# A change to a kernel

A Trainium2 kernel in raw Bass for eight cores. Each change is traced through the code before it is run; then its result is given, and at the end why.

## The inputs

From the reference program:

~~~python
D_MODEL = 1024
BATCH = 16
SEQ = 2048
DEPTH = 2
EPS = 1e-6
POOL_WINDOWS = (2, 4, 8, 16)
POOL_GROUPS = 4
POOL_DH = D_MODEL // 8
POOL_WIDTH = POOL_GROUPS * POOL_DH
CONV_WIDTH = D_MODEL // 2
CONV_K = 3
AB_IN = POOL_WIDTH + 3 * CONV_WIDTH
AB_OUT = POOL_WIDTH + CONV_WIDTH
SGU_CHUNK = 128
SGU_GROUPS = 4
SGU_DH = D_MODEL // 8
SGU_WIDTH = SGU_GROUPS * SGU_DH
SB_HEADS = 8
SB_DH = 64
SB_WIDTH = SB_HEADS * SB_DH
SB_BLOCK = 128
CD_IN = 2 * SGU_WIDTH + 3 * SB_WIDTH
CD_OUT = SGU_WIDTH + SB_WIDTH
D_FF = 4 * D_MODEL
N_AB = (DEPTH + 1) // 2
N_CD = DEPTH // 2
kernel_name = 'hybrid_pool_conv_sgu_stickbreak_trunk'
def setup_inputs(seed: int = 0) -> dict:
    key = jax.random.key(seed)
    ks = jax.random.split(key, 20)
    nrm = jax.random.normal
    f32 = jnp.float32
    res_scale = 1.0 / math.sqrt(2 * DEPTH)
    return {
        'x': nrm(ks[0], (BATCH, SEQ, D_MODEL), f32),
        'mix_norm_g': 1.0 + 0.01 * nrm(ks[1], (DEPTH, D_MODEL), f32),
        'mlp_norm_g': 1.0 + 0.01 * nrm(ks[2], (DEPTH, D_MODEL), f32),
        'ab_w_in': nrm(ks[3], (N_AB, D_MODEL, AB_IN), f32) * D_MODEL ** -0.5,
        'pool_w': nrm(ks[4], (N_AB, POOL_GROUPS, POOL_DH, POOL_DH), f32) * POOL_DH ** -0.5,
        'pool_scale': 1.0 + 0.02 * nrm(ks[5], (N_AB, POOL_GROUPS, POOL_DH), f32),
        'conv_w': nrm(ks[6], (N_AB, CONV_K, CONV_WIDTH), f32) * CONV_K ** -0.5,
        'conv_b': 0.01 * nrm(ks[7], (N_AB, CONV_WIDTH), f32),
        'ab_w_out': nrm(ks[8], (N_AB, AB_OUT, D_MODEL), f32) * AB_OUT ** -0.5 * res_scale,
        'cd_w_in': nrm(ks[9], (N_CD, D_MODEL, CD_IN), f32) * D_MODEL ** -0.5,
        'sgu_norm_g': 1.0 + 0.01 * nrm(ks[10], (N_CD, SGU_WIDTH), f32),
        'sgu_norm_b': 0.01 * nrm(ks[11], (N_CD, SGU_WIDTH), f32),
        'sgu_w': nrm(ks[12], (N_CD, SGU_GROUPS, SGU_CHUNK, SGU_CHUNK), f32) * SGU_CHUNK ** -0.5,
        'sgu_b': 1.0 + 0.01 * nrm(ks[13], (N_CD, SGU_GROUPS, SGU_CHUNK), f32),
        'cd_w_out': nrm(ks[14], (N_CD, CD_OUT, D_MODEL), f32) * CD_OUT ** -0.5 * res_scale,
        'mlp_w1': nrm(ks[15], (DEPTH, D_MODEL, D_FF), f32) * D_MODEL ** -0.5,
        'mlp_w2': nrm(ks[16], (DEPTH, D_FF, D_MODEL), f32) * D_FF ** -0.5 * res_scale,
        'final_norm_g': 1.0 + 0.01 * nrm(ks[17], (D_MODEL,), f32),
    }
~~~

## The kernel

This version passes the check below. Parts that the changes do not touch are left out, as marked.

~~~python
import contextlib
import numpy as np
import concourse.bass as bass
import concourse.mybir as mybir
from concourse.bass_utils import run_bass_kernel_spmd
F32 = mybir.dt.float32
BF16 = mybir.dt.bfloat16
AF = mybir.ActivationFunctionType
ALU = mybir.AluOpType
AXX = mybir.AxisListType.X
NCORES = 8
SEQ = 2048
D = 1024
NSEQ = 2
EPS = 1e-6
NBLK = 172
RING = 16
NAT = 5
GATES = (3, 9, 11, 12, 13, 14, 14, 14)
XGATE = 5
CTAIL = 2.0 ** -70
OFLOOR = 2.0 ** -76
VCEIL = 3.9
MM = 0.2158
ZBANKS = (4, 5)
SIDE = 6
SEVEN = {"up": False, "down": True, "qk": True}
L0_STEPS = (("a", 0), ("xb", 0), ("gc", 0), ("a", 1), ("xb", 1), ("gc", 1), ("gb", 0), ("a", 2), ("xb", 2), ("gc", 2),
            ("gb", 1), ("a", 3), ("xb", 3), ("gc", 3), ("gb", 2), ("gb", 3))
POOL_LAG, POOL_STEP = 7.0, 2.2
GATE_LAG, GATE_STEP = 3.0, 2.4
AT_FROM, AT_UPTO = 24.0, (0.5, 0.6)
PV_LAG = 15.0
ATT_STEP = 12.0
OUT_LAG = 4.0
class Sig:
    def __init__(self, name, sem, step, table, final):
        self.name, self.sem, self.step, self.table, self.final = name, sem, step, table, final
        self.n = 0
    def up(self, *key):
        self.n += self.step
        if self.final:
            assert self.table[self.name, key] == self.n, (self.name, key)
        self.table[self.name, key] = self.n
        return self.sem, self.step
    def also(self, *key):
        self.table[self.name, key] = self.n
    def at(self, *key):
        if self.final:
            return self.table[self.name, key]
        return self.table.get((self.name, key), 0)
class Eng:
    def __init__(self, e):
        self.e = e
        self.met = {}
    def wait_ge(self, sig, *key):
        v = sig.at(*key)
        if v > self.met.get(sig.name, 0):
            self.met[sig.name] = v
            self.e.wait_ge(sig.sem, v)
def in_time(lines):
    due = []
    for i, g in enumerate(lines):
        t = next(g, None)
        if t is not None:
            due.append((t, i, g))
    while due:
        k = min(range(len(due)), key=lambda x: due[x][:2])
        t, i, g = due.pop(k)
        n = next(g, None)
        if n is not None:
            due.append((max(n, t), i, g))
def _blk(W, col0):
    return np.ascontiguousarray(
        W[:, col0:col0 + 128].reshape(8, 128, 128).transpose(1, 0, 2)).reshape(128, 1024)
def _mov(W, col0):
    return np.ascontiguousarray(
        W[:, col0:col0 + 512].reshape(8, 128, 512).transpose(1, 0, 2)).reshape(128, 4096)
L0_ORDER = [o for i in range(4) for o in (4 + i, 12 + i, 3 - i, 8 + i)]
B_OUT0, B_MLP0, B_U, B_QK, B_OUT1, B_MLP1 = 16, 24, 88, 92, 100, 108
def _prep_weights(inp):
    blocks = []
    w = inp["ab_w_in"][0]
    for oc in L0_ORDER:
        blocks.append(_blk(w, oc * 128))
    w = inp["ab_w_out"][0]
    for c in range(8):
        blocks.append(_blk(w, c * 128))
    def mlp_blocks(l):
        w1 = inp["mlp_w1"][l]
        w2 = inp["mlp_w2"][l]
        for q in range(4):
            for j in range(8):
                blocks.append(_blk(w1, (q * 8 + j) * 128))
            for c in range(8):
                blocks.append(_blk(w2[q * 1024:(q + 1) * 1024], c * 128))
    mlp_blocks(0)
    w = inp["cd_w_in"][0]
    for g in range(4):
        blocks.append(_blk(w, g * 128))
    for a in range(4):
        blocks.append(_blk(w, 1024 + a * 128))
        blocks.append(_blk(w, 1536 + a * 128))
    wo = inp["cd_w_out"][0]
    for c in range(8):
        blocks.append(_blk(wo, c * 128))
    mlp_blocks(1)
    wblk = np.ascontiguousarray(np.stack(blocks, 0)).astype(np.float32, copy=False)
    wmov = np.ascontiguousarray(np.stack([_mov(w, 512), _mov(w, 2048)], 0))
    j = np.arange(128)[:, None]
    k = np.arange(128)[None, :]
    wT = inp["sgu_w"][0].transpose(2, 0, 1).reshape(128, 512)
    tril = np.tile((j <= k).astype(np.float32), (1, 4))
    sg = np.concatenate([wT, tril], axis=1).astype(np.float32)
    return dict(wblk=wblk, wmov=wmov, sg=sg)
def _prep_new(inp):
    def col(v, n):
        return v.reshape(n, 128).T
    cf = np.zeros((128, 144), np.float32)
    for i, v in enumerate((inp["mix_norm_g"][0], inp["mlp_norm_g"][0], inp["mix_norm_g"][1], inp["mlp_norm_g"][1],
                           inp["final_norm_g"])):
        cf[:, i * 8:i * 8 + 8] = col(v, 8)
    cf[:, 40:44] = inp["pool_scale"][0].T
    cf[:, 44:56] = inp["conv_w"][0].reshape(3, 4, 128).transpose(2, 0, 1).reshape(128, 12)
    cf[:, 56:60] = col(inp["conv_b"][0], 4)
    cf[:, 60] = EPS
    cf[:, 61:65] = col(inp["sgu_norm_g"][0], 4)
    cf[:, 65:69] = col(inp["sgu_norm_b"][0], 4)
    cf[:, 69] = -0.5
    for g, wdw in enumerate((2, 4, 8, 16)):
        cf[:, 80 + g * 16:96 + g * 16] = 1.0 / np.minimum(np.arange(16) + 1, wdw)
    bsb = np.ascontiguousarray(np.broadcast_to(inp["sgu_b"][0].reshape(1, 512), (128, 512))).astype(np.float32)
    floor = np.zeros((128, 2, 256), np.float32)
    q = np.arange(128)[:, None]
    k = np.arange(128)[None, :]
    floor[:, :, 128:] = (k >= q).astype(np.float32)[:, None, :]
    cb = np.concatenate([inp["pool_w"][0].transpose(1, 0, 2).reshape(128, 512), floor.reshape(128, 512)],
                        axis=1).astype(np.float32)
    return dict(ncf=cf, bsb=bsb, ncb=cb)
class Stage:
    def __init__(self, kind, s, p, l=0, part=0):
        self.kind, self.s, self.p, self.l, self.part = kind, s, p, l, part
# ... lines 143 to 151 left out
        self.off = {}
        self.seven = False
    def end(self, *tag):
        return self.at[tag][1]
    def last(self):
        return self.steps[-1][0]
# ... lines 158 to 173 left out
GROUP = (1, 2, 5, 6, 3, 7, 4)
def weight_set(st):
    return (st.kind, st.l, st.part)
ORDER = (("l0", 0, 0, 0), ("out", 0, 0, 0), ("l0", 1, 0, 0),
# ... lines 178 to 183 left out
MAIN = (0, 1, 2, 3, 7)
POOL_BANKS = (SIDE, 4)
class Plan:
# ... lines 187 to 212 left out
    def get(self, kind, s, p, l=0, part=0):
        return self.by[kind, s, p, l, part]
    def chunks(self, p, i):
        return ((p - 2) * 8 + i) // 2 + 1
    def fill(self, st):
# ... lines 218 to 223 left out
        elif st.kind == "up":
            st.seven = later and SEVEN["up"]
            if st.seven:
                steps += [(x, 4) for x in seven_order(8, True)]
            else:
                steps += [((j, t), 8) for j in range(16) for t in range(2)]
        elif st.kind == "down":
            st.seven = later and SEVEN["down"]
            if st.seven:
                steps += [(x, 8) for x in seven_order(4, False)]
            else:
                steps += [((c, t), 16) for c in range(8) for t in range(2)]
        elif st.kind == "l1":
            st.seven = later and SEVEN["qk"]
            steps += [(("v", n), 8) for n in range(8)]
            if st.seven:
                steps += [(x, 4) for x in seven_order(4, True)]
            else:
                steps += [((what, a, t), 8) for a in range(4) for what in "qk" for t in range(2)]
            steps += [(("sv", n), 8) for n in range(8)]
            steps += [(("u", g, t), 8) for g in range(4) for t in range(2)]
# ... lines 245 to 248 left out
        A, B, C = (old[0], old[3]), (old[1], old[4]), (old[2], old[2])
        if st.kind == "down":
            A, B, C = (old[0], old[0]), (old[1], old[3]), (old[2], old[4])
        for tag, m in steps:
# ... lines 253 to 261 left out
            if tag == ("v", 7):
                A, B, C = (old[0], old[3]), (old[1], old[4]), (old[2], old[5])
    def blocks(self, st):
# ... lines 265 to 280 left out
        else:
            out += [((what, a), 2, B_QK + 2 * a + k) for a in range(4) for k, what in enumerate("qk")]
        out += [(("sv", j), 2, ("m", 0, j)) for j in range(4)]
        return out + [(("u", g), 2, B_U + g) for g in range(4)]
# ... lines 285 to 301 left out
def later_stage(plan, st):
    return plan.by[st.kind, 1, 0, st.l, st.part]
class Kernel:
    def __init__(self, table, freed, stored, final):
        nc = self.nc = bass.Bass("TRN2", target_bir_lowering=False)
        self.table, self.final = table, final
        self.freed_then, self.stored_then = freed, stored
# ... lines 309 to 327 left out
        self.psum = [nc.alloc_psum_tensor("ps%d" % i, [128, 1024], F32) for i in range(4)]
# ... lines 329 to 336 left out
    def sb(self, name, shape, dt, at=None):
        n = 1
        for s in shape[1:]:
            n *= s
        size = (n * (2 if dt == BF16 else 4) + 31) // 32 * 32
        if at is None:
            at = self.off
            self.off += size
            assert self.off <= 229344, (name, self.off)
        self.addr[name] = at
        return self.nc.alloc_sbuf_tensor_at(name, list(shape), dt, offset=at)
# ... lines 348 to 414 left out
    def signals(self):
        st, nc = self.stack, self.nc
        def sig(name, step=1):
            x = self.sigs[name] = Sig(name, st.enter_context(nc.semaphore(name)), step, self.table, self.final)
            return x
        self.mm, self.sm = sig("mm"), sig("sm")
        self.ae, self.an = sig("ae"), sig("an")
        self.de, self.dt, self.dw, self.dn, self.da = sig("de"), sig("dt"), sig("dw"), sig("dn"), sig("da")
# ... lines 423 to 436 left out
        self.go = st.enter_context(nc.semaphore("go"))
    def bank(self, i):
        return self.psum[i // 2][:, (i % 2) * 512:(i % 2) * 512 + 512]
    def slot(self, pos):
        return self.ring[:, pos % RING, :]
    def slots(self, pos, n):
        return self.ring[:, pos % RING:pos % RING + n, :].rearrange("p a b -> p (a b)")
    def weight(self, pos, k):
        return self.ring[:, (pos + k // 4) % RING, (k % 4) * 128:(k % 4) * 128 + 128]
    def done_with(self, pos, n, t, sig, *key):
        for x in range(pos, pos + n):
            self.freed.setdefault(x, []).append((t, sig.name, key))
    def landed(self, e, pos, n=1):
        for i in dict.fromkeys(self.plan.piece_at[x] for x in range(pos, pos + n)):
            e.wait_ge(self.rg[self.plan.pieces[i][0] % RING], i)
    def operand(self, st):
        return self.mx[st.s if st.l == 0 else 0] if st.kind == "out" else self.xn[st.s]
    def sums(self, st):
        if st.kind == "down":
            lo, hi = self.hid
            a, b, d = self.tok[st.l, st.s, st.part]
            return {1: lambda i: lo[:, 0, i, :], 2: lambda i: hi[:, 0, i, :], 3: lambda i: hi[:, 1, i, :],
                    5: lambda i: a[:, i, :], 6: lambda i: b[:, i, :], 4: lambda i: d[:, i, :],
                    7: lambda i: lo[:, 1, i, :]}
        x, T = self.xn[st.s], self.TT
        t3 = self.hid[0][:, 0, 0:4, :] if st.kind == "l1" else x[:, 1, 0:4, :]
        return {1: lambda i: x[:, 0, i, :], 2: lambda i: x[:, 0, 4 + i, :], 3: lambda i: x[:, 1, 4 + i, :],
                5: lambda i: T[:, 0, i, :], 6: lambda i: T[:, 1, i, :], 4: lambda i: T[:, 2, i, :],
                7: lambda i: t3[:, i, :]}
# ... lines 466 to 496 left out
    def tail(self, s, p, which):
        return which == "fin" and s == 1 and p % 2 == 1
    def piecewise(self, s, p, which):
        return self.tail(s, p, which) or (s, p, which) == (0, 0, "in")
    def pool_time(self, s, p, g):
        i = 3 - g
        st = self.plan.get("l0", s, p)
        return st.end("a", i, 1) + POOL_LAG + POOL_STEP * g
    def gate_time(self, s, p, t, g):
        return self.plan.get("l1", s, p).t1 + GATE_LAG + (t * 4 + g) * GATE_STEP
    def unit_time(self, s, p, u):
        l, o = (0, 1) if s == 0 else (1, 0)
        a, b = self.plan.get("up", o, p, l, 0), self.plan.get("down" if s == 0 else "up", o, p, l, 1)
        t0, t1 = a.t0 + AT_FROM, b.t0 + (b.t1 - b.t0) * AT_UPTO[s]
        return t0 + (t1 - t0) * u / 32
    def steps_all(self, s, p):
        t = self.plan.get("att", s, p).t0
        n = 0
        for u in range(32):
            a, i = u // 8, u % 8
            for k in range(self.plan.chunks(p, i)):
                yield n, u, a, i, k, (p - 2) * 8 + i - 1 - 2 * k, t
                n += 1
                t += ATT_STEP
    def setup_time(self):
        return self.plan.get("l0", 1, 0).t0 + 10.0
    def over(self, e, kind, s, p, l=0, part=0):
        st = self.plan.get(kind, s, p, l, part)
        e.wait_ge(self.mm, st.key, st.last())
# ... lines 526 to 575 left out
    def mix0_room(self, e, s, p, l):
        if l == 0:
            if p > 0:
                self.over(e, "down", 1, p - 1, 1, 1)
        elif s == 0:
            self.over(e, "out", 0, p, 0)
            self.over(e, "down", 0, p, 0, 1)
            if p == 0:
                self.stores_over(e, 0)
        else:
            self.over(e, "out", 0, p, 1)
    def mix1_room(self, e, s, p, l):
        if l == 0:
            if p > 0:
                self.over(e, "down", 1, p - 1, 1, 1)
        elif s == 0:
            self.over(e, "out", 1, p, 0)
        else:
            self.att_over(e, 0, p)
    def att_over(self, e, s, p):
        if p < 2:
            e.wait_ge(self.sm, "z", s, p, 31)
            e.wait_ge(self.sm, "pv", s, p, 31)
        else:
            e.wait_ge(self.sm, "pva", s, p, 31)
        if p == 0:
            e.wait_ge(self.kv[0], "Ks", s)
            e.wait_ge(self.kv[1], "Vs", s)
        if p == 2:
            e.wait_ge(self.ka[0], "Ks", s)
            e.wait_ge(self.ka[1], "Vs", s)
    def scratch_over(self, e, s, p):
        if p < 2:
            for u in range(32 - NAT, 32):
                e.wait_ge(self.at_[u % NAT], s, p, u)
            e.wait_ge(self.da, "om", s, p, 3, 1)
            e.wait_ge(self.pa, "fl", s, p, 31)
        else:
            e.wait_ge(self.sm, "pva", s, p, 31)
    def xn_room(self, e, s, p, which):
# ... lines 616 to 620 left out
        elif which == "m0":
            self.over(e, "l0", s, p)
            if s == 1:
                self.over(e, "down", 0, p, 0, 1)
                if p == 0:
                    self.stores_over(e, 0)
        elif which == "in1":
            self.over(e, "up", s, p, 0, 1)
# ... lines 629 to 635 left out
        else:
            self.over(e, "up", s, p, 1, 1)
            self.over(e, "down", 0, p, 1, 1)
            if p == 0:
                self.stores_over(e, 1)
    def sent(self, e, s, p, t, c):
        e.wait_ge(self.tl[c] if self.tail(s, p, "fin") else self.ol[s][t * 4 + c % 4], s, p, t, c)
    def tok_room(self, e, st):
# ... lines 644 to 655 left out
        else:
            self.over(e, "out", 1, p, 1)
            self.over(e, "down", 0, p, 1, 1)
            if p == 0:
                self.stores_over(e, 1)
    def stores_over(self, e, l):
        self.sums_over(e, self.plan.get("down", 0, 0, l, 1))
    def sums_over(self, e, st):
        if later_stage(self.plan, st).seven:
            for i in range(3):
                e.wait_ge(self.cst[st.kind][i], "end", st.key)
    def hid_done(self, e, up, j, t):
        if up.seven and t == 1 and j % 2 == 1:
            e.wait_ge(self.de, "up", up.key, j, 1)
        else:
            e.wait_ge(self.ae, "up", up.key, j, t)
    def hid_half(self, e, up, half, t):
        j = 8 * half + 7
        self.hid_done(e, up, j, t)
        self.hid_done(e, up, j - 1, t)
    def hid_time(self, up, j, t):
        if up.seven:
            return up.end(j // 2, {(0, 0): 2, (0, 1): 3, (1, 0): 4, (1, 1): 7}[j % 2, t]) + 1.8
        return up.end(j, t) + 1.6
    def added(self, e, st, t, c):
        if st.seven:
            g, x = c // 2, c % 2
            e.wait_ge(self.de, "add", st.key, (g, {(0, 0): 2, (0, 1): 4, (1, 0): 3, (1, 1): 7}[t, x]))
        else:
            e.wait_ge(self.de, "add", st.key, (c, t))
    def h_final(self, e, s, p, which, t, c):
        if which == "in":
            e.wait_ge(self.xl[s][t][c >> s], p)
        elif which in ("m0", "m1"):
            self.added(e, self.plan.get("out", s, p, int(which[1])), t, c)
        else:
            self.added(e, self.plan.get("down", s, p, 0 if which == "in1" else 1, 1), t, c)
    def qk_done(self, e, s, p, a, which, t):
        st = self.plan.get("l1", s, p)
        if st.seven and which == 1 and t == 1:
            e.wait_ge(self.de, "d7", st.key, a)
        else:
            e.wait_ge(self.ae, "qk", s, p, a, which, t)
    def mixed(self, e, st, t):
        s, p = st.s, st.p
        if st.l == 0:
            e.wait_ge(self.ae, "pl", s, p, 0, t)
            e.wait_ge(self.de, "gb", s, p, 3, t)
        else:
            e.wait_ge(self.da, "gt", s, p, t, 3)
            if p < 2:
                e.wait_ge(self.da, "av", s, p, 3, t)
            else:
                e.wait_ge(self.da, "ava", s, p, 3, t)
    def pe_program(self, pe, units):
        lines = [self.pe_main(pe, units)]
# ... lines 712 to 722 left out
    def bank_free(self, pe, b):
        for sig, key in self.free.get(b, ()):
            pe.wait_ge(sig, *key)
# ... lines 726 to 739 left out
    def rows8(self, pe, st, tag, pos, x, t, last=None):
        self.landed(pe, pos, 2)
        b = st.bank[tag]
        self.bank_free(pe, b)
        out = self.bank(b)
        for k in range(8):
            if k == 7 and last:
                pe.wait_ge(*last)
            i = pe.e.matmul(out, lhsT=self.weight(pos, k), rhs=x[:, t, k, :], start=(k == 0), stop=(k == 7))
        i.then_inc(*self.mm.up(st.key, tag))
        if t == 1:
            self.done_with(pos, 2, st.at[tag][1], self.mm, st.key, tag)
# ... lines 752 to 785 left out
    def pe_up(self, pe, st):
        x = self.xn[st.s]
        for tag, m in st.steps:
            j, t = tag
            yield st.at[tag][0]
            pe.wait_ge(self.dn, "ap", st.s, st.p, "m%d" % st.l, t, 7)
            self.rows8(pe, st, tag, st.pos + st.off[j], x, t)
            self.free[st.bank[tag]] = [(self.ae, ("up", st.key, j, t))]
    def pe_up7(self, pe, st):
        yield from self.pe_seven(pe, st, 8, "m%d" % st.l, st.l, lambda g, t, j: ("up", st.key, 2 * g + j, t))
    def pe_seven(self, pe, st, groups, which, sums, final):
        s, p = st.s, st.p
        ops = self.sums(st)
        for g, prod in seven_order(groups, True):
            tag = (g, prod)
            yield st.at[tag][0]
# ... lines 802 to 826 left out
            for i in range(4):
                ins = pe.e.matmul(out, lhsT=self.weight(pos, i), rhs=ops[prod](i), start=(prod in (1, 5) and i == 0),
                                  stop=(i == 3), skip_group_check=True)
            ins.then_inc(*self.mm.up(st.key, tag))
            self.done_with(pos, 1, st.at[tag][1], self.mm, st.key, tag)
# ... lines 832 to 838 left out
        up = self.plan.get("up", st.s, st.p, st.l, st.part)
# ... lines 840 to 856 left out
    def pe_down7(self, pe, st):
        up = self.plan.get("up", st.s, st.p, st.l, st.part)
        ops = self.sums(st)
        for g, prod in seven_order(4, False):
            tag = (g, prod)
            yield st.at[tag][0]
# ... lines 863 to 888 left out
            for i in range(8):
                ins = pe.e.matmul(out, lhsT=self.weight(pos, i), rhs=ops[prod](i), start=(prod in (1, 5) and i == 0),
                                  stop=(i == 7), skip_group_check=True)
            ins.then_inc(*self.mm.up(st.key, tag))
            self.done_with(pos, 2, st.at[tag][1], self.mm, st.key, tag)
            if prod in (2, 3, 4):
                self.free[b] = [(self.de, ("add", st.key, tag))]
    def pe_l1(self, pe, st):
        s, p = st.s, st.p
        x = self.xn[s]
        for tag, m in st.steps:
# ... lines 900 to 917 left out
            elif what in ("q", "k", "u"):
# ... lines 919 to 921 left out
                self.free[st.bank[tag]] = [(self.ae, ("u", s, p, a, t) if what == "u" else
                                            ("qk", s, p, a, "qk".index(what), t))]
            elif tag == (0, 1):
                yield from self.pe_seven(pe, st, 4, "in1", 2, lambda g, t, j: ("qk", s, p, g, j, t))
    def pe_norm(self, pe, s, p, which, start, length):
        x = self.xn[s]
        L = length / 2
        if self.piecewise(s, p, which):
            for t, c, due, n in self.chunk_times(s, p, which, start, L):
# ... lines 931 to 936 left out
                i = pe.e.matmul(self.bank(b), lhsT=self.ones[:], rhs=x[:, t, c, :], start=(n == 0), stop=(n == 7),
                                skip_group_check=True)
                if n == 7:
                    i.then_inc(*self.sm.up("ss", s, p, which, t))
                    self.free[b] = [(self.an, ("ln", s, p, which, t))]
            return
        for t in range(2):
            yield start + (t + 0.45) * L
            pe.wait_ge(self.dn, "sum", s, p, which, t)
            self.bank_free(pe, SIDE)
            i = pe.e.matmul(self.bank(SIDE), lhsT=self.ones[:], rhs=x[:, t, 0, :], start=True, stop=True)
            i.then_inc(*self.sm.up("ss", s, p, which, t))
            self.free[SIDE] = [(self.an, ("ln", s, p, which, t))]
# ... lines 950 to 963 left out
    def pe_pool(self, pe, s, p):
        for g in (3, 2, 1, 0):
            for t in range(2):
                yield self.pool_time(s, p, g) + 0.3 * t
                pe.wait_ge(self.cl[1], "pool")
                pe.wait_ge(self.de, "pb", s, p, g)
                b = POOL_BANKS[t]
                self.bank_free(pe, b)
                i = pe.e.matmul(self.bank(b), lhsT=self.cb[:, g * 128:(g + 1) * 128],
                                rhs=self.pb[:, t * 512:(t + 1) * 512], start=True, stop=True)
                i.then_inc(*self.sm.up("pl", s, p, g, t))
                self.free[b] = [(self.ae, ("pl", s, p, g, t))]
    def pe_gates(self, pe, s, p):
        for t in range(2):
            for g in range(4):
# ... lines 979 to 983 left out
                for n in range(4):
                    i = pe.e.matmul(b[:, n * 128:(n + 1) * 128], lhsT=self.vnb[:, t * 4 + n, g * 128:(g + 1) * 128],
                                    rhs=self.wmt[:, g * 128:(g + 1) * 128], start=True, stop=True, skip_group_check=True)
                i.then_inc(*self.sm.up("gt", s, p, t, g))
                self.free[SIDE] = [(self.da, ("gt", s, p, t, g))]
    def pe_scores(self, pe, s, p):
        mx = self.mx[0]
        for u in range(32):
# ... lines 992 to 1003 left out
            if p == 1 and i == 0:
                pe.wait_ge(self.kv[2], "Kh", s)
                for hh in range(2):
                    hp = slice(hh * 64, hh * 64 + 64)
                    pe.e.matmul(self.bank(ZBANKS[hh])[:, 0:128], lhsT=mx[hp, t, 4 + a, qb * 128:(qb + 1) * 128],
                                rhs=self.Kh[hp, a, :], start=True, stop=True, skip_group_check=True)
            for hh in range(2):
                hp = slice(hh * 64, hh * 64 + 64)
                ins = pe.e.matmul(self.bank(ZBANKS[hh])[:, 256 - w:256], lhsT=mx[hp, t, 4 + a, qb * 128:(qb + 1) * 128],
                                  rhs=self.K[hp, a, m0 * 128:m0 * 128 + w], start=True, stop=True, skip_group_check=True)
            ins.then_inc(*self.sm.up("z", s, p, u))
            for z in ZBANKS:
                self.free[z] = [(self.an, ("keep", s, p, u))]
    def pe_values(self, pe, s, p):
        b = self.bank(SIDE)
        for u in range(32):
# ... lines 1020 to 1031 left out
            for n, (j, k) in enumerate(blocks):
                for hh in range(2):
                    vc = slice(a * 128 + hh * 64, a * 128 + hh * 64 + 64)
                    v = self.V[:, k - p * 8, vc] if k >= p * 8 else self.Vh[:, vc]
                    ins = pe.e.matmul(b[hh * 64:hh * 64 + 64, qb * 128:(qb + 1) * 128], lhsT=v,
                                      rhs=self.AT[u % NAT][:, hh * 2 + j, :], start=(n == 0), stop=(n == len(blocks) - 1),
                                      skip_group_check=True)
            ins.then_inc(*self.sm.up("pv", s, p, u))
            self.free[SIDE] = [(self.da, ("av", s, p, a, t))]
    def pe_attend(self, pe, s, p):
        mx = self.mx[0]
        b = self.bank(SIDE)
        for n, u, a, i, k, lo, due in self.steps_all(s, p):
# ... lines 1045 to 1058 left out
            for x in (0, 1):
# ... lines 1060 to 1062 left out
                for hh in range(2):
                    hp = slice(hh * 64, hh * 64 + 64)
                    ins = pe.e.matmul(self.bank(ZBANKS[hh])[:, x * 128:x * 128 + 128],
                                      lhsT=mx[hp, t, 4 + a, qb * 128:(qb + 1) * 128],
                                      rhs=keys[hp, a, m * 128:m * 128 + 128], start=True, stop=True, skip_group_check=True)
            ins.then_inc(*self.sm.up("za", s, p, n))
            for z in ZBANKS:
# ... lines 1070 to 1073 left out
                self.bank_free(pe, SIDE)
            first, last = k == 0, k == self.plan.chunks(p, i) - 1
            for x in (1, 0):
                if lo + x < 0:
                    continue
                end = last and (x == 0 or lo < 0)
                vals, m = (self.V, lo + x - base) if lo + x >= base else (self.Vp, lo + x)
                for hh in range(2):
                    vc = slice(a * 128 + hh * 64, a * 128 + hh * 64 + 64)
                    ins = pe.e.matmul(b[hh * 64:hh * 64 + 64, qb * 128:(qb + 1) * 128], lhsT=vals[:, m, vc],
                                      rhs=self.AT[n % 2][:, hh * 2 + x, :], start=(first and x == 1), stop=end,
                                      skip_group_check=True)
            if last:
                ins.then_inc(*self.sm.up("pva", s, p, u))
            else:
                ins.then_inc(*self.sm.up("pvn", s, p, n))
            self.free[SIDE] = [(self.da, ("ava", s, p, a, t))]
    def pe_checks(self, pe):
        st = self.plan.get("l1", 0, 0)
        yield self.setup_time()
        pe.wait_ge(self.dn, "wmt")
        self.bank_free(pe, SIDE)
        i = pe.e.matmul(self.bank(SIDE), lhsT=self.ones[:], rhs=self.wmt[:], start=True, stop=True)
        i.then_inc(*self.sm.up("wsum"))
        self.free[SIDE] = [(self.dn, ("R",))]
        yield st.t0 + 18.0
        self.bank_free(pe, SIDE)
        for k in range(8):
            pe.wait_ge(self.an, "vsq", k)
            i = pe.e.matmul(self.bank(SIDE), lhsT=self.ones[:], rhs=self.vsq[:, k, :], start=(k == 0), stop=(k == 7))
        i.then_inc(*self.sm.up("vsum"))
        self.free[SIDE] = [(self.dn, ("vmax",))]
        yield 1e9
        pe.wait_ge(self.dn, "bad")
        self.bank_free(pe, SIDE)
        i = pe.e.matmul(self.bank(SIDE)[:, 0:1], lhsT=self.ones[:], rhs=self.fl3[:, 0:1], start=True, stop=True)
        i.then_inc(*self.sm.up("bad"))
    def act_program(self, act, units):
        lines = [self.act_main(act, units)]
        lines += [self.act_norm(act, *x) for x in self.norms(units)]
        for s in range(2):
            for p in units:
                lines += [self.act_conv(act, s, p), self.act_pool(act, s, p)]
                if p < 2:
                    lines += [self.act_keep(act, s, p), self.act_squares(act, s, p)]
                else:
                    lines.append(self.act_attend(act, s, p))
        lines += [self.act_out(act, *x) for x in self.norms(units) if self.tail(*x[:3])]
        if 0 in units:
            lines.append(self.act_bound(act))
        in_time(lines)
    def copy(self, act, out, b, func=AF.Copy):
        return act.e.activation(out=out, in_=self.bank(b), func=func)
    def act_main(self, act, units):
        for st in self.plan.stages:
            if st.p not in units:
                continue
            if st.kind == "l0":
                yield from self.act_l0(act, st)
            elif st.kind == "up":
                yield from (self.act_up7(act, st) if st.seven else self.act_up(act, st))
            elif st.kind == "down" and st.seven:
                yield from self.act_down7(act, st)
            elif st.kind == "l1":
                yield from self.act_l1(act, st)
    def act_l0(self, act, st):
        s, p = st.s, st.p
        for tag, m in st.steps:
            what, i, t = tag
            if what not in ("xb", "a"):
                continue
            yield st.end(*tag) + 0.2
            act.wait_ge(self.mm, st.key, tag)
            self.conv_room(act, s, p, i, what)
            c = t * 512
            out = self.XB[:, c:c + 512] if what == "xb" else self.PA[:, 16 + c:528 + c]
            self.copy(act, out, st.bank[tag]).then_inc(*self.ae.up(what, s, p, i, t))
    def act_conv(self, act, s, p):
        for i in range(4):
            st = self.plan.get("l0", s, p)
            yield st.end("gc", i, 1) + 1.2
            act.wait_ge(self.cl[4], "cf")
            act.wait_ge(self.de, "gc", s, p, i, 1)
            self.conv_room(act, s, p, i, "y")
            act.e.activation(out=self.Y[i % 2][:], in_=self.PR[:, 2:1026], func=AF.Identity, scale=self.cf[:, 52 + i:53 + i],
                             bias=self.cf[:, 56 + i:57 + i]).then_inc(*self.ae.up("y", s, p, i))
    def act_pool(self, act, s, p):
        mx = self.mx[s]
        for g in (3, 2, 1, 0):
            for t in range(2):
                yield self.pool_time(s, p, g) + 0.3 * t + 0.4
                act.wait_ge(self.sm, "pl", s, p, g, t)
                (self.mix0_room if s == 0 else self.mix1_room)(act, s, p, 0)
                act.e.activation(out=mx[:, t, g, :], in_=self.bank(POOL_BANKS[t]), func=AF.Copy,
                                 scale=self.cf[:, 40 + g:41 + g]).then_inc(*self.ae.up("pl", s, p, g, t))
    def square_relu(self, act, st, b, j, t):
        act.e.activation(out=self.bank(b), in_=self.bank(b), func=AF.Relu).then_inc(*self.ae.up("relu", st.key, j, t))
        act.wait_ge(self.ae, "relu", st.key, j, t)
        act.e.activation(out=self.hid[j // 8][:, t, j % 8, :], in_=self.bank(b),
                         func=AF.Square).then_inc(*self.ae.up("up", st.key, j, t))
    def act_up(self, act, st):
        for tag, m in st.steps:
            j, t = tag
            yield st.end(*tag) + 0.2
            act.wait_ge(self.mm, st.key, tag)
            self.hid_room(act, st, j)
            self.square_relu(act, st, st.bank[tag], j, t)
    def cs_room(self, e, st):
        s, p, l = st.s, st.p, st.l
        if (l, s) == (0, 0):
            self.over(e, "out", 0, p, 0)
        elif (l, s) == (1, 1):
            self.over(e, "out", 1, p, 1)
            self.over(e, "down", 0, p, 1, 1)
            self.att_over(e, 1, p)
        else:
            self.over(e, "l1", 1 - s, p)
    def act_up7(self, act, st):
        c = self.cs[st.l, st.s]
        for tag, m in st.steps:
            g, prod = tag
            if prod in (6, 7):
                continue
            yield st.end(*tag) + 0.2
            act.wait_ge(self.mm, st.key, tag)
            b = st.bank[tag]
            if prod == 1:
                for sig, key in self.onto[st.key, g]:
                    act.wait_ge(sig, *key)
                self.copy(act, self.bank(st.bank[g, 6]), b).then_inc(*self.ae.up("f1", st.key, g))
            elif prod == 5:
                if g < 2:
                    self.cs_room(act, st)
                    if st.part == 1:
                        act.wait_ge(self.de, "up", self.plan.get("up", st.s, st.p, st.l, 0).key, 15, 1)
                else:
                    act.wait_ge(self.de, "up", st.key, 2 * g - 3, 1)
                self.copy(act, c[g % 2][:], b).then_inc(*self.ae.up("f5", st.key, g))
            else:
                j, t = {2: (0, 0), 3: (0, 1), 4: (1, 0)}[prod]
                j += 2 * g
                self.hid_room(act, st, j)
                self.square_relu(act, st, b, j, t)
    def act_down7(self, act, st):
        for g in range(4):
            yield st.end(g, 1) + 0.2
            act.wait_ge(self.mm, st.key, (g, 1))
            for sig, key in self.onto[st.key, g]:
                act.wait_ge(sig, *key)
            self.copy(act, self.bank(st.bank[g, 6]), st.bank[g, 1]).then_inc(*self.ae.up("f1", st.key, g))
    def qk_out(self, a, j, t):
        return self.mx[0][:, t, 4 + a, :] if j == 0 else self.K[:, a, t * 512:(t + 1) * 512]
    def act_l1(self, act, st):
        s, p = st.s, st.p
        for tag, m in st.steps:
            what = tag[0]
            if what == "v":
                continue
            if what in ("q", "k"):
                a, t = tag[1:]
                yield st.end(*tag) + 0.2
                act.wait_ge(self.mm, st.key, tag)
                self.mix0_room(act, s, p, 1)
                self.mix1_room(act, s, p, 1)
                j = "qk".index(what)
                self.copy(act, self.qk_out(a, j, t), st.bank[tag]).then_inc(*self.ae.up("qk", s, p, a, j, t))
            elif what == "sv":
                yield st.end(*tag) + 0.2
                act.wait_ge(self.mm, st.key, tag)
                b = st.bank[tag]
                self.copy(act, self.bank(b), b, AF.Gelu).then_inc(*self.ae.up("sg", s, p, tag[1]))
            elif what == "u":
                g, t = tag[1:]
                yield st.end(*tag) + 0.2
                act.wait_ge(self.mm, st.key, tag)
                self.mix0_room(act, s, p, 1)
                self.copy(act, self.mx[0][:, t, g, :], st.bank[tag], AF.Gelu).then_inc(*self.ae.up("u", s, p, g, t))
            else:
                g, prod = tag
                if prod in (6, 7):
                    continue
                yield st.end(*tag) + 0.2
                act.wait_ge(self.mm, st.key, tag)
                b = st.bank[tag]
                if prod == 1:
                    for sig, key in self.onto[st.key, g]:
                        act.wait_ge(sig, *key)
                    self.copy(act, self.bank(st.bank[g, 6]), b).then_inc(*self.ae.up("f1", st.key, g))
                elif prod == 5:
                    if g < 2:
                        self.over(act, "down", 1 - s if s == 1 else 0, p, 0, 1)
                    else:
                        act.wait_ge(self.de, "d7", st.key, g - 2)
                    self.copy(act, self.cq[g % 2][:], b).then_inc(*self.ae.up("f5", st.key, g))
                else:
                    self.mix0_room(act, s, p, 1)
                    self.mix1_room(act, s, p, 1)
                    j, t = {2: (0, 0), 3: (0, 1), 4: (1, 0)}[prod]
                    self.copy(act, self.qk_out(g, j, t), b).then_inc(*self.ae.up("qk", s, p, g, j, t))
    def act_norm(self, act, s, p, which, start, length):
        h, x = self.h[s], self.xn[s]
        L = length / 2
        if self.piecewise(s, p, which):
            last = which == "fin"
            order = self.chunk_times(s, p, which, start, L)
            for t, c, due, n in order:
                yield due
                self.h_final(act, s, p, which, t, c)
                self.xn_room(act, s, p, which)
                act.e.activation(out=x[:, t, c, :], in_=h[:, t, c, :],
                                 func=AF.Square).then_inc(*self.an.up("sq", s, p, which, t, c))
                if last:
                    act.wait_ge(self.an, "sq", s, p, which, t, c)
                    act.e.activation(out=h[:, t, c, :], in_=h[:, t, c, :], func=AF.Copy,
                                     scale=self.cf[:, 32 + c:33 + c]).then_inc(*self.an.up("scaled", s, p, t, c))
                if n == 7:
                    yield due + 2.2
                    self.act_rstd(act, s, p, which, t, (SIDE, 4)[t])
            return
        for t in range(2):
            for q in range(2):
                yield start + (t + 0.14 * q) * L
                for c in range(4 * q, 4 * q + 4):
                    self.h_final(act, s, p, which, t, c)
                self.xn_room(act, s, p, which)
                r = slice(q * 4, q * 4 + 4)
                act.e.activation(out=x[:, t, r, :], in_=h[:, t, r, :],
                                 func=AF.Square).then_inc(*self.an.up("sq", s, p, which, t, q))
            yield start + (t + 0.5) * L
            self.act_rstd(act, s, p, which, t, SIDE)
    def act_out(self, act, s, p, which, start, length):
        for t, _, due, n in self.chunk_times(s, p, which, start, length / 2):
            for c in range(1, 8, 2):
                if n == 7:
                    yield due + 4.5 + 0.1 * c
                    self.send(act, s, p, t, c)
    def act_rstd(self, act, s, p, which, t, b):
        m = self.ms[t]
        act.wait_ge(self.cl[4], "cf")
        act.wait_ge(self.sm, "ss", s, p, which, t)
        if t in self.ms_user:
            act.wait_ge(self.dn, *self.ms_user[t])
        self.ms_user[t] = ("ap", s, p, which, t, 7)
        act.e.activation(out=m[:], in_=self.bank(b), func=AF.Ln, scale=1.0 / D,
                         bias=self.cf[:, 60:61]).then_inc(*self.an.up("ln", s, p, which, t))
        act.wait_ge(self.an, "ln", s, p, which, t)
        act.e.activation(out=m[:], in_=m[:], func=AF.Exp, scale=-0.5).then_inc(*self.an.up("rs", s, p, which, t))
# ... lines 1321 to 1333 left out
    def act_squares(self, act, s, p):
        for a in range(4):
            for t in range(2):
                yield self.unit_time(s, p, a * 8 + t * 4 + 3) + PV_LAG + 1.5
                act.wait_ge(self.da, "av", s, p, a, t)
                if a > 0:
                    act.wait_ge(self.da, "om", s, p, a - 1, t)
                else:
                    self.over(act, "l1", s, p)
                q0 = 256 if p == 0 and t == 0 else 0
                act.e.activation(out=self.sq[s][t][:, q0:512], in_=self.mx[0][:, t, 4 + a, q0:512],
                                 func=AF.Square).then_inc(*self.an.up("osq", s, p, a, t))
# ... lines 1346 to 1358 left out
    def act_bound(self, act):
        st = self.plan.get("l1", 0, 0)
        for k in range(8):
            yield st.t0 + 4.0 + k
            self.landed(act, st.pos + k)
            act.wait_ge(self.dn, "wmt")
            self.over(act, "up", 0, 0, 0, 1)
            self.sums_over(act, self.plan.get("up", 0, 0, 0, 1))
            act.e.activation(out=self.vsq[:, k, :], in_=self.slot(st.pos + k),
                             func=AF.Square).then_inc(*self.an.up("vsq", k))
            self.done_with(st.pos + k, 1, st.t0 + 6.0 + k, self.an, "vsq", k)
# ... lines 1370 to 1392 left out
    def plus(self, dve, out, b, other):
        return dve.e.tensor_tensor(out=out, in0=self.bank(b), in1=other, op=ALU.add)
# ... lines 1395 to 1428 left out
    def dve_conv(self, dve, s, p):
        for i in range(4):
# ... lines 1431 to 1435 left out
            Y = self.Y[i % 2]
# ... lines 1437 to 1459 left out
    def back(self, e, st, t, c):
        if st.kind == "out" and st.l == 1 and (t, c // 4) != (0, 0):
            e.wait_ge(self.hl[t * 2 + c // 4 - 1], st.s, st.p)
    def dve_add(self, dve, st):
        h = self.h[st.s]
        for tag, m in st.steps:
            c, t = tag
            yield st.end(*tag) + (OUT_LAG if st.kind == "out" else 0.2)
            dve.wait_ge(self.mm, st.key, tag)
            self.back(dve, st, t, c)
            self.plus(dve, h[:, t, c, :], st.bank[tag], h[:, t, c, :]).then_inc(*self.de.up("add", st.key, tag))
    def dve_add7(self, dve, st):
        h = self.h[st.s]
        to = {5: (1, 1), 6: (1, 0), 2: (0, 0), 3: (1, 0), 7: (1, 1), 4: (0, 1)}
# ... lines 1474 to 1549 left out
    def st6_room(self, e, s, p):
        if s == 1 or p > 0:
            e.wait_ge(self.de, "sv", 1 - s, p if s == 1 else p - 1, 7)
    def vnb_room(self, e, s, p):
        self.over(e, "down", 1 - s if s == 1 else 0, p, 0, 1)
# ... lines 1555 to 1570 left out
    def dve_norm(self, dve, s, p, which, start, length):
        h, x = self.h[s], self.xn[s]
        col = {"in": 0, "m0": 8, "in1": 16, "m1": 24, "fin": 32}[which]
        L = length / 2
# ... lines 1575 to 1654 left out
        up = self.plan.get("up", st.s, st.p, st.l, st.part)
        lo, hi = self.hid
        a, b, d = self.tok[st.l, st.s, st.part]
        after = self.plan.get("out", 1, st.p, 1).t0 + 2.0 if (st.l, st.s, st.part) == (1, 0, 1) else 0.0
# ... lines 1659 to 1738 left out
    def dve_attend(self, dve, s, p):
# ... lines 1740 to 1746 left out
        for n, u, a, i, k, lo, due in self.steps_all(s, p):
# ... lines 1748 to 1778 left out
            if i % 4 == 3 and k == self.plan.chunks(p, i) - 1:
                yield due + 0.85 * ATT_STEP
                dve.wait_ge(self.sm, "pva", s, p, u)
                dve.e.tensor_copy(out=self.mx[0][:, i // 4, 4 + a, :],
                                  in_=self.bank(SIDE)).then_inc(*self.da.up("ava", s, p, a, i // 4))
    def dve_setup(self, dve):
        yield -100.0
# ... lines 1786 to 1830 left out
    def checked(self, p, u):
        return p * 8 + u % 8 > 1
    def flag_count(self):
        return 2 * sum(self.checked(p, u) for s in range(2) for p in range(2) for u in range(32))
    def on_pool(self, st):
        return st.l == 1 and st.kind == "down"
# ... lines 1837 to 1896 left out
    def pool_program(self, pool, units):
        lines = [self.pool_ring(pool, units)]
        for s in range(2):
            for p in units:
                lines += [self.pool_conv(pool, s, p), self.pool_windows(pool, s, p), self.pool_pow(pool, s, p),
                          self.pool_attention(pool, s, p)]
        if 0 in units:
            lines.append(self.pool_setup(pool))
            for st in self.plan.stages:
                if st.first and st.kind == "down" and self.on_pool(st):
                    lines.append(self.weight_sums(pool, st))
        in_time(lines)
# ... lines 1909 to 1951 left out
    def pool_windows(self, pool, s, p):
        for g in (3, 2, 1, 0):
            i = 3 - g
            st = self.plan.get("l0", s, p)
            PA = self.PA
# ... lines 1957 to 1980 left out
    def pool_pow(self, pool, s, p):
        st = self.plan.get("l1", s, p)
        for n in range(8):
            yield st.end("sv", n) + 2.3
            pool.wait_ge(self.cl[4], "cf")
            pool.wait_ge(self.de, "var", s, p, n)
            q = self.st6[:, n, 7:8]
            pool.e.tensor_tensor(out=q, in0=q, in1=self.cf[:, 69:70], op=ALU.pow).then_inc(*self.pa.up("pow", s, p, n))
# ... lines 1989 to 2003 left out
    def pool_setup(self, pool):
        yield -30.0
        pool.wait_ge(self.xl[0][1][5], 0)
        pool.e.dma_start(out=self.cb[:, 0:512], in_=self.ncb_d[:, 0:512]).then_inc(*self.cl[1].up("pool"))
        yield self.setup_time()
        pool.e.dma_start(out=self.cb[:, 512:1024], in_=self.ncb_d[:, 512:1024]).then_inc(*self.cl[0].up("floor"))
# ... lines 2010 to 2030 left out
    def sp_setup(self, sp):
        yield -100.0
        sp.e.dma_start(out=self.cf[:], in_=self.ncf_d).then_inc(*self.cl[4].up("cf"))
        yield self.setup_time() - 12.0
        sp.e.dma_start(out=self.sgst[:], in_=self.sg_d).then_inc(*self.cl[2].up("sg"))
        sp.e.dma_start(out=self.R[:].rearrange("p g t -> p (g t)"), in_=self.bsb_d).then_inc(*self.cl[3].up("bsb"))
# ... lines 2037 to 2060 left out
    def sp_out(self, sp, s, p, which, start, length):
        L = length / 2
# ... lines 2063 to 2073 left out
    def send(self, e, s, p, t, c):
        e.wait_ge(self.dn, "ap", s, p, "fin", t, c)
        tail = self.tail(s, p, "fin")
        j = t * 4 + c % 4
        data = self.h[s][:, t, c, :] if tail else self.stg[s][j][:]
        sig = self.tl[c] if tail else self.ol[s][j]
        col = (p % 2) * 1024 + t * 512
        e.e.dma_start(out=self.oT[s, c * 128:(c + 1) * 128, col:col + 512], in_=data).then_inc(*sig.up(s, p, t, c))
# ... lines 2082 to 2147 left out
    def sp_turn(self, sp, s, p):
        for u in range(32):
            yield self.unit_time(s, p, u) + 3.4
            sp.wait_ge(self.da, "A", s, p, u)
            if u >= NAT:
                sp.wait_ge(self.sm, "pv", s, p, u - NAT)
            elif s == 1 or p > 0:
                sp.wait_ge(self.sm, "pv", 1 - s, p if s == 1 else p - 1, 31)
            sp.e.dma_start_transpose(out=self.AT[u % NAT][:], in_=self.A[s][u % 2][:]).then_inc(*self.at_[u % NAT].up(s, p, u))
    def sp_turn_all(self, sp, s, p):
        ends = {}
        for n, u, a, i, k, lo, due in self.steps_all(s, p):
            ends[n] = ("pva", s, p, u) if k == self.plan.chunks(p, i) - 1 else ("pvn", s, p, n)
            yield due + 0.4 * ATT_STEP
            sp.wait_ge(self.da, "Aa", s, p, n)
            if n >= 2:
                sp.wait_ge(self.sm, *ends[n - 2])
            sp.e.dma_start_transpose(out=self.AT[n % 2][:], in_=self.A[s][0][:]).then_inc(*self.at_[n % 2].up(s, p, n))
    def sp_weights(self, sp, st):
        later = later_stage(self.plan, st)
        dst = self.cw[weight_set(st)]
        for name, n, src in self.plan.blocks(st):
# ... lines 2170 to 2177 left out
            elif later.seven and (st.kind == "up" or name[0] in ("q", "k")):
                g, x = (name // 2, name % 2) if st.kind == "up" else (name[1], "qk".index(name[0]))
                a, n, col = (0, 2, later.off[g, 1]) if x == 0 else (1, 1, later.off[g, 4])
            yield when
# ... lines 2182 to 2187 left out
    def first_use(self, st, name):
        if st.kind in ("out", "up"):
            return (name, 0)
        if st.kind == "down":
            return (name[0], 0)
        return (name[0], 0) if name[0] in ("v", "sv") else name + (0,)
# ... lines 2194 to 2213 left out
    def build(self):
        nc = self.nc
        with self.stack as stack:
            block = stack.enter_context(nc.Block())
            def rest(e, eng, program, first):
                eng.wait_ge(self.dn, "verdict")
                far = e.value_load(self.fl4[0:1, 0:1])
                with e.If(far != 0):
                    if first:
                        e.sem_inc(self.go, 1)
                    e.wait_ge(self.go, 1)
                    program(eng, (2, 3))
            def pe(e):
                eng = Eng(e)
                self.pe_program(eng, (0, 1))
                rest(e, eng, self.pe_program, False)
            def act(e):
                eng = Eng(e)
                self.act_program(eng, (0, 1))
                rest(e, eng, self.act_program, False)
            def dve(e):
                eng = Eng(e)
                self.dve_program(eng, (0, 1))
                rest(e, eng, self.dve_program, False)
            def pool(e):
                eng = Eng(e)
                self.pool_program(eng, (0, 1))
                rest(e, eng, self.pool_program, False)
            def sp(e):
                eng = Eng(e)
                self.sp_program(eng, (0, 1))
                rest(e, eng, self.sp_program, True)
            block.tensor(pe)
            block.scalar(act)
# ... lines 2248 to 2251 left out
_CACHE = {}
def _program():
    table, freed, stored = {}, {}, {}
    for k in range(3):
        m = Kernel(table, freed, stored, k == 2)
        nc = m.build()
        freed, stored = m.freed, m.stored
    return nc
# ... lines 2260 to 2279 left out
~~~

## The check

Each version is built for the chip and then run in the instruction-level simulator with its race detector on. The run must end, and the outputs must be finite and agree with the reference within bounds. A version can fail by a data race, a semaphore race, a deadlock, NaN or inf, wrong values, a read of memory that it has not written, or a refusal by the build. The simulator fills memory that was never written with NaN and refuses most reads of bytes that still belong to an earlier tile.

## Change 1, to the kernel above

~~~diff
--- before.py
+++ after.py
@@ -24,7 +24,7 @@
 MM = 0.2158
 ZBANKS = (4, 5)
 SIDE = 6
-SEVEN = {"up": False, "down": True, "qk": True}
+SEVEN = {"up": True, "down": True, "qk": True}
 L0_STEPS = (("a", 0), ("xb", 0), ("gc", 0), ("a", 1), ("xb", 1), ("gc", 1), ("gb", 0), ("a", 2), ("xb", 2), ("gc", 2),
             ("gb", 1), ("a", 3), ("xb", 3), ("gc", 3), ("gb", 2), ("gb", 3))
 POOL_LAG, POOL_STEP = 7.0, 2.2
~~~

### Trace

1. The diff has one hunk: `SEVEN["up"]` goes from False to True. It touches every "up" stage whose weights have been used before. Steps become `(x, 4)` over `seven_order(8, True)`. `pe_up7`, `act_up7` and the unseen `dve_up7` replace the plain path. Buffers involved are `self.cs`, `self.TT`, `xn`, `hid`, the five MAIN banks, the weights in `cw`, and the semaphores `ae`, `de`, `mm` and `cst["up"]`.

2. Which stages change? `st.seven = later and SEVEN["up"]`. The first visit of each weight set stays plain, while `later_stage` names the s=1, p=0 stage of the same l and part. `sums_over(st)` tests that later stage, so for "up" it now waits on `cst["up"][0..2]` "end". Construction of `cst` is left out; "down" and "up" are handled by the same expression.

3. Work per stage. Plain: 16 x 2 steps of 8 matmuls, 256. Seven: 8 groups x 7 products x 4 = 224. This is consistent with K = 8 blocks split into halves of 4, row pairs (2g, 2g+1) and two token halves. `pe_seven` runs `for i in range(4)` and reads `self.weight(pos, i)`, one slot of 4x128, and `done_with(pos, 1, ...)` frees that one slot.

4. Are the operands defined for "up"? `sums(st)` falls past the "down" branch: products 1, 2, 3 read `x[:,0,i]`, `x[:,0,4+i]`, `x[:,1,4+i]`; products 5, 6, 4 read TT; product 7 reads `x[:,1,0:4]`, an area inside xn. For i = 0..3 all indices are inside 8. The code that writes the token sums is left out.

5. Accumulation groups: `start=(prod in (1, 5) and i == 0)`. ScalarE copies product 1's bank into the bank of product 6 before later products add to it. The Trainium skill's PSUM page says a matmul without the first flag adds where the bit is set, and that engine writes leave the bits alone. The bank of (g, 6) therefore needs set bits over all 512 columns. In MAIN banks every prior matmul covers a whole bank, leaving all bits set, and the working "down" and "qk" branches use the same copy with the same f1 signal. The first such bank in an up stage was written by earlier full-width steps. This closes as far as printed.

6. Do the f5 buffers get reused early? For g=0,1 `cs_room` waits; g=2 waits de "up" key 2*2-3 = 1, t=1, the Vector output of group 0; g=3 waits j=3, group 1; g=7 waits j=11, group 5. With `c[g % 2]` each is the previous user. In part 1, g=0 and g=1 wait for part 0's j=15, group 7, covering both buffers on the in-order Vector queue. Closed.

7. Can `cs_room` wait on a later stage? (0,0) waits "out" 0; (1,1) waits "out" 1, "down" 0 and attention 1; the others wait "l1" of the other sequence. `unit_time` puts attention s=0 during up (l0, s1), so l1 of s=0 precedes it, and attention s=1 during up (l1, s0), so l1 of s=1 precedes it. No forward wait appears.

8. Do readers of hid know the new producers? Product 7 gives (j odd, t=1). `act_up7` handles 2, 3, 4 as (2g,0), (2g,1), (2g+1,0). `hid_done` waits `de "up"` exactly for `up.seven and t == 1 and j % 2 == 1`, otherwise `ae`. `hid_half` waits both j and j-1, separately covering DVE's and ScalarE's last items. Closed.

9. Does the weight staging for "up" clash with `vsq`? `act_bound` waits `over("up",0,0,0,1)` and `sums_over` on that same stage, a wait that was empty before and is live now. The DVE writer of those sums is earlier in planned time. The remaining staging locations are in the hidden `memory` and `weight_sums`, so nothing can be claimed there.

10. ScalarE hazards: `square_relu` has the wait between Relu and Square on one bank, and writes PSUM in fp32. Banks 4, 5 and 6 stay with attention and norms, since `MAIN = (0, 1, 2, 3, 7)`.

11. Precision: sums of activations and weights add rounding ahead of a squared ReLU. Down and qk already carry this; the branch enters a residual stream with small output weights. The check's bound is not printed.

12. Timing shift: stages shorten, so `unit_time` compresses. Orders on each engine are regenerated by `in_time`, and `hid_time` has its own seven branch.

13. Weighing: no printed line fails. The riskiest access is the f5 write to `cs`, closed by `cs_room` and `de "up"` 2g-3. Residual risk is an unseen alias of `cs` or the staging, then precision. The forecast is a pass.

Verdict before the run: it passes the check (chance of passing: 64 in 100).

### Result

The version failed with a data race.

~~~text
RaceCondition: Single-core race (core 0)
WRITE(cs110_159) without proper synchronization with prior op READ(tok1011_145) that updates cst_down1 to 64, but this WRITE only waited on cst_down1 >= 48. The prior op is SDMA packets on HWDGE queue of SP (qSPDynamicHW) engines 0,1,2,3,4,5,6,7,8,9,10,11,12,13,14,15 (#301 on engine 0).
Prior Instruction I-62173 :  SP DMACopy out=[dt.bfloat16@cw_down11_set+9216:[[28672, 128], [1, 4096]]] in=[dt.bfloat16@tok1011_145_set:[[4096, 128], [1, 4096]]] queue=qSPDynamicHW mode=Copy oob_is_err=True cce_op=AluOpType.bypass single_packet=False ant_dge_precooked=True  update:S[cst_down1]+=16
Current Instruction I-33938 : ACT Activation out=[dt.float32@cs110_159_set:[[512, 128], [1, 512]]] in=[dt.float32@ps0_set:[[1024, 128], [1, 512]], 0, 1, 0] func=ActivationFunctionType.Copy  update:S[ae]++1
~~~

## Trying a fix

The message's WRITE is a ScalarE Copy into `cs110_159`. By its name and `self.cs[st.l, st.s]`, this is the product 5 buffer of the l=1, s=1 up stage, reached through `act_up7` only since change 1. The prior READ is an SP DMA storing `tok1011_145` into `cw_down11_set`. It raises `cst_down1` to 64; the Copy knows only 48. The buffers likely share bytes. For (1, 1), `cs_room` waits on "out", on "down" 0 and on attention. `over` waits on `mm`, so it proves the matmuls finished, not the DMA's reads. `xn_room` and `tok_room` follow the same "down" wait with `stores_over(e, 1)` at p == 0; `cs_room` omits it. The repair must supply that wait before the first Copy; `cs_room` covers both halves of the pair. The other printed room functions with that "down" wait already have it.

~~~diff
--- before.py
+++ after.py
@@ -1186,4 +1186,6 @@
             self.over(e, "out", 1, p, 1)
             self.over(e, "down", 0, p, 1, 1)
+            if p == 0:
+                self.stores_over(e, 1)
             self.att_over(e, 1, p)
         else:
~~~

The added wait takes the "end" count of all three `cst["down"]` semaphores for the first l=1, part 1 down stage, which should include the 64 of the message. Those stores belong to an earlier stage, and `tok_room` already waits for them, so a deadlock is unlikely. No space is added. The remaining risk is a second fault behind this one: a left-out alias of the new "up" staging, or precision. A pass is more likely than not. Chance of passing: 70 in 100.

The patched version failed with a data race.

~~~text
RaceCondition: Single-core race (core 0)
WRITE(cs010_155) without proper synchronization with prior op WRITE(carry0_102) which is DVE instruction #3197, but this WRITE is only synchronized with DVE instructions through #3196.
Prior Instruction I-48133 : DVE TensorCopy out=[dt.float32@carry0_102_set:[[2, 128], [1, 2]]] in=[dt.float32@C00_95_set:[[512, 128], [256, 2]]]  update:S[da]++1
Current Instruction I-37080 : ACT Activation out=[dt.float32@cs010_155_set:[[512, 128], [1, 512]]] in=[dt.float32@ps1_set:[[1024, 128], [1, 512]], 0, 1, 0] func=ActivationFunctionType.Copy  update:S[ae]++1
~~~

### A second try, on top of the first

The first fault is gone; one that it hid now shows, in the other arm of `cs_room`. The current WRITE is ScalarE's Copy into `cs010_155`, the l=0, s=1 buffer. The prior WRITE is the Vector copy into `carry0_102`, #3197; the Copy is ordered only through #3196. The carry likely belongs to `dve_attend`, which serves p >= 2, and shares bytes with `cs`. `over` on "l1" 0 says nothing of that attention. In-order TensorE lends order back to "pva", then the transpose, then "Aa"; #3196 is likely the last "Aa", with the carry copy behind it. So `att_over` would fall short. The repair must supply a `da` count past the carry: "ava" 3, 1, the loop's last Vector copy. (1, 0) has the same gap; (1, 1) gets "ava" through "out", by `mixed`.

~~~diff
--- before.py
+++ after.py
@@ -1191,4 +1191,6 @@
         else:
             self.over(e, "l1", 1 - s, p)
+            if p >= 2:
+                e.wait_ge(self.da, "ava", 1 - s, p, 3, 1)
     def act_up7(self, act, st):
         c = self.cs[st.l, st.s]
~~~

`da` rises in Vector order and the "ava" copy follows every earlier step of `dve_attend`, so its count should cover #3197. The key exists, since `mixed` waits for it. The wait deadlocks if a left-out plan line places attention after the up stage; the reported near-complete order speaks against that for (0, 1), and symmetry for (1, 0). Another hidden alias of the attention scratch, the "up" staging or precision could still fail it. Chance of passing: 64 in 100.

The patched version passed the check.

The run confirms both added waits together; no run showed a fault that the (1, 0) half of the second would cure, and the patched version was not run on a chip. Both races are cured with change 1 kept whole. The "ava" wait orders a little more than the carry needs. That #3196 is the last "Aa", that the carry copy belongs to `dve_attend`, and where attention stands in the plan, were guesses at left-out lines; that a wait made only for p >= 2 cured the race agrees with the second.

## Why change 1 failed

Two rules decide the case. From the Trainium skill's DMA page: only a DMA's full semaphore increment shows that it has finished. A matmul count cannot stand in for it unless that matmul was itself ordered after the DMA's completion. The second is about compute: a wait on one Vector instruction orders nothing that Vector issues after it, so the count must reach the carry copy.

In the previous kernel `act_up7` never ran, so neither write existed.

On a chip nothing else orders the first write after the DMA read, so a late store could put overwritten bytes into the sums that later stages reload (not run).

The trace in hindsight. Step 7 stopped short. Its finding that no wait points forward is true. It listed what `cs_room` waits for, "(1,1) waits "out" 1, "down" 0 and attention 1", and asked only whether a wait pointed forward. It never asked whether the list was complete for all users of the bytes, and step 13 then named `cs_room` as the closing line.

The printed room functions showed the first gap. `tok_room` and the last branch of `xn_room` both follow `self.over(e, "down", 0, p, 1, 1)` with `if p == 0: self.stores_over(e, 1)`; `cs_room` has the same `over` call without it.

The second gap lay in "the others wait "l1" of the other sequence". Step 7 placed attention by `unit_time` alone. For p >= 2 `act_program` picks `act_attend`, and `steps_all` times its steps from an "att" stage of its own, so its scratch needed a separate look. The layout that makes the carry share bytes with `cs` is not printed.

Step 9 also leaned on "earlier in planned time", which orders nothing between engines; only a wait does. Its remark that the `sums_over` wait becomes live is right. The counts in step 3 (256 and 224) and the `de` keys in step 6 hold. The word "Closed" in step 6 does not: for the first use of each buffer it rested on `cs_room`. Step 13 did name an unseen alias of `cs` as residual risk, but followed it no further.

To carry over. When a switch activates a path that writes a shared scratch buffer, compare its room function with those of buffers freed by the same stage, and check in every phase of the program that DMA stores and the last small engine writes to the bytes are awaited as well as the matmuls, directly or through another wait that is itself ordered after them.
